# A change to a kernel

A Trainium2 kernel in Tile. Each change is traced through the code before it is run; then its result is given, and at the end why.

## The inputs

From the reference program:

~~~python
D_MODEL = 1024
BATCH = 1
SEQ = 2048
DEPTH = 1
POOL_WINDOWS = (2, 4, 8, 16)
POOL_GROUPS = len(POOL_WINDOWS)
POOL_GROUP_DIM = D_MODEL // 8
POOL_WIDTH = POOL_GROUPS * POOL_GROUP_DIM
HGRN_HEAD_DIM = 128
HGRN_HEADS = D_MODEL // HGRN_HEAD_DIM
HGRN_WIDTH = HGRN_HEADS * HGRN_HEAD_DIM
CHUNK = 64
NORM_EPS = 1e-6
IN_SIZES = (POOL_WIDTH, POOL_WIDTH, HGRN_WIDTH, HGRN_WIDTH, HGRN_WIDTH, HGRN_WIDTH, D_MODEL, D_MODEL)
IN_WIDTH = sum(IN_SIZES)
kernel_name = "hybrid_pool_hgrn2_gated_block"
_drawn_inputs = setup_inputs
def setup_inputs(seed: int = 0) -> dict:
    key = jax.random.key(seed)
    ks = jax.random.split(key, 16)
    L, D = DEPTH, D_MODEL
    nrm = jax.random.normal
    return {
        "x": nrm(ks[0], (BATCH, SEQ, D), jnp.float32),
        "c": nrm(ks[1], (BATCH, D), jnp.float32),
        "w_ada": nrm(ks[2], (L, D, 3 * D), jnp.float32) * (0.5 * D ** -0.5),
        "b_ada": nrm(ks[3], (L, 3 * D), jnp.float32) * 0.02,
        "g_pre": 1.0 + 0.02 * nrm(ks[4], (L, D), jnp.float32),
        "g_post": 1.0 + 0.02 * nrm(ks[5], (L, D), jnp.float32),
        "w_in": nrm(ks[6], (L, D, IN_WIDTH), jnp.float32) * D ** -0.5,
        "pool_w": nrm(ks[7], (L, POOL_GROUPS, POOL_GROUP_DIM, POOL_GROUP_DIM), jnp.float32) * POOL_GROUP_DIM ** -0.5,
        "pool_scale": 1.0 + 0.02 * nrm(ks[8], (L, POOL_WIDTH), jnp.float32),
        "lb_logits": nrm(ks[9], (L, HGRN_WIDTH), jnp.float32),
        "hgrn_norm_g": 1.0 + 0.02 * nrm(ks[10], (L, HGRN_HEAD_DIM), jnp.float32),
        "w_pool_o": nrm(ks[11], (L, POOL_WIDTH, D), jnp.float32) * POOL_WIDTH ** -0.5,
        "w_hgrn_o": nrm(ks[12], (L, HGRN_WIDTH, D), jnp.float32) * HGRN_WIDTH ** -0.5,
        "w_out": nrm(ks[13], (L, D, D), jnp.float32) * D ** -0.5,
    }
def setup_inputs(seed=0):
    import zlib
    import numpy as np
    out = dict(_drawn_inputs(seed))
    spreads = {}
    factors = {'g_pre': 6.838, 'g_post': 22.411, 'pool_scale': 26.62, 'hgrn_norm_g': 64.0}
    for name, (base, spread) in spreads.items():
        noise = np.random.default_rng([zlib.crc32(name.encode()), seed]).standard_normal(out[name].shape)
        drawn = base * np.exp(spread * noise) if base else spread * noise
        out[name] = __import__('jax').numpy.asarray(drawn.astype(out[name].dtype))
    for name, factor in factors.items():
        out[name] = (out[name] * factor).astype(out[name].dtype)
    return out
~~~

## The kernel

This version passes the check below.

~~~python
from contextlib import ExitStack
import numpy as np
import concourse.bass as bass
import concourse.tile as tile
from concourse import mybir
from concourse._compat import with_exitstack
F32 = mybir.dt.float32
F32R = mybir.dt.float32r
BF16 = mybir.dt.bfloat16
U8 = mybir.dt.uint8
I32 = mybir.dt.int32
AF = mybir.ActivationFunctionType
ALU = mybir.AluOpType
AX = mybir.AxisListType
MUL, ADD, SUB, MAX, MIN = ALU.mult, ALU.add, ALU.subtract, ALU.max, ALU.min
P = 128
SEQ = 2048
D = 1024
T = 512
NT = T // P
NPASS = SEQ // T
KT = D // P
NH = 8
NG = 4
WINDOWS = (2, 4, 8, 16)
HALO = 16
EPS = 1e-6
O_PV, O_PG, O_Q, O_F, O_I, O_G, O_MP, O_MH = 0, 512, 1024, 2048, 3072, 4096, 5120, 6144
LOOK = 3
MASK_W = P + 7 * 64
LAG = 2
def _constants():
    s = np.arange(P)[:, None]
    t = np.arange(P)[None, :]
    def odd(h):
        return np.array([i for i in range(P) if (i // h) % 2 == 1])
    cols = []
    def add(full, idx):
        m = full[:, idx] if idx is not None else full
        cols.append(m)
    add((s <= t) & (s // 2 == t // 2), None)
    add((s // 4 == t // 4) & (s % 4 < 2), odd(2))
    for h in (4, 16):
        add((s // (2 * h) == t // (2 * h)) & (s % (2 * h) < h), odd(h))
        b = (s // (4 * h) == t // (4 * h))
        add(b & (s % (4 * h) >= h) & (s % (4 * h) < 2 * h), odd(2 * h))
        add(b & (s % (4 * h) < h), odd(2 * h))
    mask = np.concatenate(cols, axis=1).astype(np.int32)
    cnt = np.ones((P, NG * HALO), np.float32)
    for g, w in enumerate(WINDOWS):
        for i in range(HALO):
            cnt[:, g * HALO + i] = 1.0 / min(i + 1, w)
    return {"ident": np.eye(P, dtype=np.float32), "mask": mask, "icnt": cnt}
@with_exitstack
def tile_block(ctx: ExitStack, tc: tile.TileContext, x, c, w_ada, b_ada, g_pre, g_post, w_in,
               pool_w, pool_scale, lb_logits, hgrn_norm_g, w_pool_o, w_hgrn_o, w_out,
               ident_d, mask_d, icnt_d, out):
    nc = tc.nc
    V, A, G, PE = nc.vector, nc.scalar, nc.gpsimd, nc.tensor
    x, out = x[0], out[0]
    w_ada, w_in = w_ada[0], w_in[0]
    w_pool_o, w_hgrn_o, w_out, pool_w = w_pool_o[0], w_hgrn_o[0], w_out[0], pool_w[0]
    cst = ctx.enter_context(tc.tile_pool(name="cst", bufs=1))
    wp = ctx.enter_context(tc.tile_pool(name="wp", bufs=LOOK))
    hp = ctx.enter_context(tc.tile_pool(name="hp", bufs=1))
    xp = ctx.enter_context(tc.tile_pool(name="xp", bufs=4))
    ap_ = ctx.enter_context(tc.tile_pool(name="ap", bufs=19))
    vp = ctx.enter_context(tc.tile_pool(name="vp", bufs=8))
    qp = ctx.enter_context(tc.tile_pool(name="qp", bufs=5))
    sp = ctx.enter_context(tc.tile_pool(name="sp", bufs=8))
    pj = ctx.enter_context(tc.tile_pool(name="pj", bufs=4, space=bass.MemoryType.PSUM))
    ph = ctx.enter_context(tc.tile_pool(name="ph", bufs=1, space=bass.MemoryType.PSUM))
    px = ctx.enter_context(tc.tile_pool(name="px", bufs=2, space=bass.MemoryType.PSUM))
    def atile(name, dt=F32):
        return ap_.tile([P, T], dt, tag="a", name=name)
    ident = cst.tile([P, P], F32, name="ident")
    nc.sync.dma_start(ident, ident_d)
    rows = ap_.tile([P, T], F32, tag="a", name="rows")[0:48, 0:P]
    G.memset(rows, 0.0)
    r0 = 0
    idx = {}
    for nm, src, n in (("c", c[0:1, :], 8), ("bsh", b_ada[0:1, 0:D], 8), ("bsc", b_ada[0:1, D:2 * D], 8),
                       ("gpre", g_pre[0:1, :], 8), ("lb", lb_logits[0:1, :], 8),
                       ("psc", pool_scale[0:1, :], 4), ("ng", hgrn_norm_g[0:1, :], 1)):
        nc.sync.dma_start(rows[r0:r0 + n, :], src.rearrange("o (r k) -> (o r) k", k=P))
        idx[nm] = (r0, r0 + n)
        r0 += n
    mask = cst.tile([P, MASK_W], U8, name="mask")
    icnt = cst.tile([P, NG * HALO], F32, name="icnt")
    def const_setup():
        for o, w in ((0, T), (T, MASK_W - T)):
            mi = ap_.tile([P, T], I32, tag="a", name=f"mask_i{o}")
            nc.sync.dma_start(mi[:, 0:w], mask_d[:, o:o + w])
            G.tensor_copy(mask[:, o:o + w], mi[:, 0:w])
        nc.sync.dma_start(icnt, icnt_d)
    pst = px.tile([P, T], F32, tag="px", name="pst")
    PE.transpose(pst[:, 0:48], rows, ident[0:48, 0:48])
    vec = cst.tile([P, 48], F32, name="vec")
    V.tensor_copy(vec, pst[:, 0:48])
    def col(nm, i=None):
        a, b = idx[nm]
        return vec[:, a:b] if i is None else vec[:, a + i:a + i + 1]
    small = cst.tile([P, 64], F32, name="small")
    lbe, lbr, lbp = small[:, 0:8], small[:, 8:16], small[:, 16:24]
    lb, oml, cact = small[:, 24:32], small[:, 32:40], small[:, 40:48]
    csg = small[:, 48:56]
    V.tensor_tensor(lbe, col("lb"), col("lb"), op=SUB)
    A.activation(lbe, lbe, AF.Exp)
    V.reciprocal(lbr, lbe)
    V.tensor_tensor(lbp, lbe, lbr, op=MUL)
    V.tensor_tensor(lb, lbp, lbp, op=SUB)
    V.tensor_scalar(lb, lb, 0.0, 1.0, op0=MAX, op1=MIN)
    V.tensor_scalar(oml, lb, -1.0, 1.0, op0=MUL, op1=ADD)
    A.activation(csg, col("c"), AF.Sigmoid)
    V.tensor_tensor(cact, col("c"), csg, op=MUL)
    mh = cst.tile([P, 8], F32, name="mh")
    G.memset(mh, -0.5)
    ko = "(k p) n -> p k n"
    units = []
    def u_in(o, w=P):
        units.append((w_in[:, o:o + w].rearrange(ko, p=P), KT, w))
    def u_rows(src, q, o):
        units.append((src[q * 256:(q + 1) * 256, o:o + 512].rearrange(ko, p=P), 2, 512))
    prepped = {}
    state = {"next": 0, "use": 0}
    def prep():
        i = state["next"]
        if i >= len(units):
            return
        state["next"] = i + 1
        src, nk, w = units[i]
        raw = wp.tile([P, 1024], F32, tag="wraw", name=f"wraw{i}")
        n = nk * w
        nc.sync.dma_start(raw[:, 0:n].rearrange("p (k n) -> p k n", n=w), src)
        hi = wp.tile([P, 1024], F32R, tag="whi", name=f"whi{i}")
        A.copy(hi[:, 0:n], raw[:, 0:n])
        lo = wp.tile([P, 1024], F32R, tag="wlo", name=f"wlo{i}")
        V.tensor_tensor(lo[:, 0:n], raw[:, 0:n], hi[:, 0:n].bitcast(F32), op=SUB)
        prepped[i] = (hi, lo)
    def take():
        i = state["use"]
        state["use"] = i + 1
        while state["next"] < min(i + LOOK, len(units)):
            prep()
        return prepped.pop(i)
    def mm(o, l, r, start, stop):
        PE.matmul(o, lhsT=l, rhs=r, start=start, stop=stop)
    def proj(rhs, nk, name):
        hi, lo = take()
        ps = pj.tile([P, T], F32, tag="pj", name=name)
        for k in range(nk):
            wh, wl = hi[:, k * P:(k + 1) * P], lo[:, k * P:(k + 1) * P]
            rh, rl = rhs[k]
            mm(ps, wh, rh, k == 0, False)
            mm(ps, wh, rl, False, False)
            mm(ps, wl, rh, False, k == nk - 1)
        return ps
    def split(src32, hi, lo):
        A.copy(hi, src32)
        V.tensor_tensor(lo, src32, hi.bitcast(F32), op=SUB)
    psa = ph.tile([P, T], F32, tag="ph", name="psa")
    shv = cst.tile([P, 8], F32, name="shv")
    scv = cst.tile([P, 8], F32, name="scv")
    onec = cst.tile([P, 1], F32, name="onec")
    G.memset(onec, 1.0)
    def ada_load(q):
        parts = []
        for w in range(2):
            for k2 in range(4):
                wa = atile(f"wa{q}_{w}_{k2}")
                o = w * D + q * 256
                nc.sync.dma_start(wa.rearrange("p (k n) -> p k n", n=256),
                                  w_ada[k2 * 256:(k2 + 1) * 256, o:o + 256].rearrange(ko, p=P))
                parts.append(wa)
        return parts
    def ada_cols(q, parts):
        acc = atile(f"acc{q}")
        psr = px.tile([P, T], F32, tag="px", name=f"psr{q}")
        def src(w, kk):
            return parts[w * 4 + kk // 2][:, (kk % 2) * 256:(kk % 2 + 1) * 256]
        for kk in range(KT):
            mm(psr[0:1, 0:256], cact[:, kk:kk + 1], src(0, kk), kk == 0, kk == KT - 1)
        row = acc[0:1, 256:512]
        A.copy(row, psr[0:1, 0:256])
        a = acc[:, 0:256]
        V.tensor_scalar(a, src(1, 0), cact[:, 0:1], None, op0=MUL)
        for kk in range(1, KT):
            V.scalar_tensor_tensor(a, src(1, kk), cact[:, kk:kk + 1], a, op0=MUL, op1=ADD)
        for i in range(2):
            cc = q * 2 + i
            mm(psa[:, cc:cc + 1], row[:, i * P:(i + 1) * P], onec[0:1, :], True, True)
            mm(psa[:, 8 + cc:9 + cc], a[:, i * P:(i + 1) * P], onec, True, True)
        sl = slice(q * 2, q * 2 + 2)
        V.tensor_tensor(shv[:, sl], psa[:, sl], col("bsh")[:, sl], op=ADD)
        V.tensor_tensor(scv[:, sl], psa[:, 8 + q * 2:10 + q * 2], col("bsc")[:, sl], op=ADD)
        V.scalar_tensor_tensor(scv[:, sl], scv[:, sl], 1.0, col("gpre")[:, sl], op0=ADD, op1=MUL)
    pwh = cst.tile([P, NG * P], F32R, name="pwh")
    pwl = cst.tile([P, NG * P], F32R, name="pwl")
    def poolw_setup():
        pw = atile("pw_raw")
        nc.sync.dma_start(pw.rearrange("p (g d) -> p g d", d=P), pool_w.rearrange("g c d -> c g d"))
        split(pw, pwh, pwl)
    gg = cst.tile([P, D], F32, name="gg")
    def gate_setup():
        ones = atile("ones")[:, 0:P]
        G.memset(ones, 1.0)
        acc = xp.tile([P, D], F32, tag="x", name="gacc")
        for kk in range(KT):
            wa = wp.tile([P, 1024], F32, tag="wraw", name=f"wg{kk}")
            nc.sync.dma_start(wa, w_ada[kk * P:(kk + 1) * P, 2 * D:3 * D])
            if kk == 0:
                V.tensor_scalar(acc, wa, cact[:, 0:1], None, op0=MUL)
            else:
                V.scalar_tensor_tensor(acc, wa, cact[:, kk:kk + 1], acc, op0=MUL, op1=ADD)
        bg = xp.tile([P, D], F32, tag="x", name="bg")
        nc.sync.dma_start(bg, b_ada[0:1, 2 * D:3 * D].broadcast_to([P, D]))
        nc.sync.dma_start(gg, g_post[0:1, :].broadcast_to([P, D]))
        for n in range(2):
            sl = slice(n * 512, (n + 1) * 512)
            pg = px.tile([P, T], F32, tag="px", name=f"pgate{n}")
            mm(pg, ones, acc[:, sl], True, True)
            V.tensor_tensor(bg[:, sl], pg, bg[:, sl], op=ADD)
        V.tensor_tensor(gg, gg, bg, op=MUL)
    S = [cst.tile([P, P], F32, name=f"S{h}") for h in range(NH)]
    for h in range(NH):
        G.memset(S[h], 0.0)
    PT = [cst.tile([P, NT, P], F32, name=f"PT{i}") for i in range(2)]
    for i in range(2):
        G.memset(PT[i], 0.0)
    halo = cst.tile([P, NG, HALO], F32, name="halo")
    G.memset(halo, 0.0)
    def v2(ap, n):
        return ap.rearrange("p (a b) -> p a b", b=n)
    def v4(ap, n):
        return ap.rearrange("p (c a b) -> p c a b", c=NT, b=n)
    def bc(ap, n):
        return ap.unsqueeze(2).broadcast_to([P, ap.shape[1], n])
    def bc4(ap, n):
        q = ap.rearrange("p (c a) -> p c a", c=NT)
        return q.unsqueeze(3).broadcast_to([P, NT, q.shape[2], n])
    def tt(o, a, b, op=MUL, e=None):
        (e or V).tensor_tensor(o, a, b, op=op)
    def f_job(p, h, cx):
        n = f"{p}_{h}"
        ps = proj(cx["hT"], KT, "psf" + n)
        F = atile("F" + n)
        A.activation(F, ps, AF.Sigmoid)
        A.activation(F, F, AF.Identity, bias=lb[:, h:h + 1], scale=oml[:, h:h + 1])
        V.tensor_scalar(F, F, 1e-30, None, op0=MAX)
        K = atile("K" + n)
        A.activation(K, F, AF.Identity, bias=1.0, scale=-1.0)
        KP = atile("KP" + n)
        f1, k1, kp1 = v2(F, 2), v2(K, 2), v2(KP, 2)
        A.copy(kp1[:, :, 0], k1[:, :, 0])
        V.reciprocal(kp1[:, :, 1], f1[:, :, 1])
        A.activation(kp1[:, :, 1], kp1[:, :, 1], AF.Identity, bias=-1.0, scale=1.0)
        TT = atile("TT" + n)
        Tb = {1: F}
        o = 0
        for hh in (1, 2, 4, 8, 16, 32, 64):
            w = T // (2 * hh)
            a = v2(Tb[hh], 2)
            Tb[2 * hh] = TT[:, o:o + w]
            o += w
            tt(Tb[2 * hh], a[:, :, 0], a[:, :, 1])
        cx["hd"][h] = {"F": F, "K": K, "KP": KP, "Tb": Tb}
    def q_job(p, h, cx):
        n = f"{p}_{h}"
        ps = proj(cx["hT"], KT, "psq" + n)
        sg = atile("sq" + n)
        A.activation(sg, ps, AF.Sigmoid)
        QR = qp.tile([P, NT, 192], F32, tag="qr", name="QR" + n)
        tt(QR[:, :, 0:P], ps.rearrange("p (c t) -> p c t", t=P), sg.rearrange("p (c t) -> p c t", t=P))
        cx["hd"][h]["QR"] = QR
        active.append(hgrn(p, h, cx))
    def g_job(p, h, cx):
        n = f"{p}_{h}"
        ps = proj(cx["hT"], KT, "psg" + n)
        sg = atile("sgg" + n)
        A.activation(sg, ps, AF.Sigmoid)
        tt(sg, ps, sg)
        cx["hd"][h]["sg"] = sg
    def v_job(p, grp, q, cx):
        if q == 0:
            cx["psV"] = [pj.tile([P, T], F32, tag="pj", name=f"psV{p}_{grp}_{t}") for t in range(NT)]
        pss = cx["psV"]
        hi, lo = take()
        for k2 in range(2):
            k = 2 * q + k2
            wh, wl = hi[:, k2 * 512:(k2 + 1) * 512], lo[:, k2 * 512:(k2 + 1) * 512]
            for t in range(NT):
                xh, xl = cx["hT"][k][0][:, t * P:(t + 1) * P], cx["hT"][k][1][:, t * P:(t + 1) * P]
                mm(pss[t], xh, wh, k == 0, False)
                mm(pss[t], xh, wl, False, False)
                mm(pss[t], xl, wh, False, k == KT - 1)
        if q == 3:
            for t in range(NT):
                vt = vp.tile([P, T], F32, tag="v", name=f"V{p}_{grp}_{t}")
                A.copy(vt, pss[t])
                cx["V"][grp, t] = vt
    def hgrn(p, h, cx):
        n = f"{p}_{h}"
        pt = PT[h % 2]
        hd = cx["hd"][h]
        F, K, KP, Tb, QR = hd["F"], hd["K"], hd["KP"], hd["Tb"], hd["QR"]
        def te(hh, i):
            return v2(Tb[hh], 2)[:, :, i]
        def vv(cc):
            return cx["V"][h // 4, cc][:, (h % 4) * P:(h % 4 + 1) * P]
        def kup(hh):
            a = v2(K, 2 * hh)[:, :, 0:hh]
            tt(a, a, bc(te(hh, 1), hh))
        def qup(hh):
            a = v2(Q, 2 * hh)[:, :, hh:2 * hh]
            tt(a, a, bc(te(hh, 0), hh))
        moff = [0]
        def put(dst, src, w):
            m = mask[:, moff[0]:moff[0] + w]
            if len(dst.shape) == 3:
                m = m.unsqueeze(1).broadcast_to([P, NT, w])
            else:
                b = dst.shape[3]
                m = m.rearrange("p (a b) -> p a b", b=b).unsqueeze(1).broadcast_to([P, NT, w // b, b])
                src = src.rearrange("p c (a b) -> p c a b", b=b)
            V.copy_predicated(dst, m, src)
            moff[0] += w
        def pview(hh):
            return pt.rearrange("p c (a b) -> p c a b", b=2 * hh)[:, :, :, hh:2 * hh]
        q1 = QR[:, :, 0:P]
        Q = atile("Q" + n)
        fc = v4(F, 2)
        q1v = q1.rearrange("p c (a b) -> p c a b", b=2)
        tt(q1v[:, :, :, 1], q1v[:, :, :, 1], fc[:, :, :, 1])
        tt(v4(Q, 2), q1v, bc4(te(1, 0), 2))
        f4 = v4(F, 4)
        r2 = QR[:, :, P:192].rearrange("p c (a b) -> p c a b", b=2)
        q2 = v4(Q, 4)[:, :, :, 2:4]
        tt(r2, q2, f4[:, :, :, 1:2].broadcast_to([P, NT, 32, 2]))
        tt(q2, r2, f4[:, :, :, 0:1].broadcast_to([P, NT, 32, 2]))
        kup(1)
        kup(2)
        yield
        s1 = ph.tile([P, NT, 256], F32, tag="ph", name="sA" + n)
        for cc in range(NT):
            mm(s1[:, cc, 0:192], KP[:, cc * P:(cc + 1) * P], QR[:, cc, :], True, True)
        put(pt, s1[:, :, 0:P], P)
        put(pview(2), s1[:, :, P:192], 64)
        def build(hh):
            X = qp.tile([P, NT, 192], F32, tag="qr", name=f"X{hh}_{n}")
            def xv(i, b):
                return X[:, :, i * 64:(i + 1) * 64].rearrange("p c (a b) -> p c a b", b=b)
            A.copy(xv(0, hh), v4(Q, 2 * hh)[:, :, :, hh:2 * hh])
            qup(hh)
            qo = v4(Q, 4 * hh)[:, :, :, 2 * hh:4 * hh]
            A.copy(xv(1, 2 * hh), qo)
            tq = Tb[hh].rearrange("p (a b) -> p a b", b=4)
            tt(xv(2, 2 * hh), qo, bc4(tq[:, :, 1], 2 * hh))
            tt(qo, xv(2, 2 * hh), bc4(tq[:, :, 0], 2 * hh))
            return X
        X = build(4)
        yield
        for hh in (4, 16):
            s2 = ph.tile([P, NT, 256], F32, tag="ph", name=f"s{hh}_{n}")
            for cc in range(NT):
                mm(s2[:, cc, 0:192], K[:, cc * P:(cc + 1) * P], X[:, cc, :], True, True)
            if hh == 4:
                X = build(16)
            put(pview(hh), s2[:, :, 0:64], 64)
            put(pview(2 * hh), s2[:, :, 64:128], 64)
            put(pview(2 * hh), s2[:, :, 128:192], 64)
            kup(hh)
            kup(2 * hh)
            yield
        s3 = ph.tile([P, NT, 256], F32, tag="ph", name="s64" + n)
        for cc in range(NT):
            mm(s3[0:64, cc, 0:64], K[:, cc * P:cc * P + 64], Q[:, cc * P + 64:(cc + 1) * P], True, True)
        A.copy(pt[0:64, :, 64:128], s3[0:64, :, 0:64])
        kup(64)
        qup(64)
        yield
        pk = px.tile([P, T], F32, tag="px", name="pk" + n)
        for cc in range(NT):
            PE.transpose(pk[:, cc * P:(cc + 1) * P], K[:, cc * P:(cc + 1) * P], ident)
        KS = atile("KS" + n)
        A.copy(KS, pk)
        yield
        pd = px.tile([P, NT, P], F32, tag="px", name="pd" + n)
        for cc in range(NT):
            mm(pd[:, cc, :], KS[:, cc * P:(cc + 1) * P], vv(cc), True, True)
        SC = atile("SC" + n)
        sts = [S[h]]
        for cc in range(NT):
            nxt = SC[:, cc * P:(cc + 1) * P]
            V.scalar_tensor_tensor(nxt, sts[-1], Tb[128][:, cc:cc + 1], pd[:, cc, :], op0=MUL, op1=ADD)
            sts.append(nxt)
        yield
        po = px.tile([P, NT, P], F32, tag="px", name="po" + n)
        for cc in range(NT):
            mm(po[:, cc, :], pt[:, cc, :], vv(cc), True, False)
            mm(po[:, cc, :], Q[:, cc * P:(cc + 1) * P], sts[cc], False, True)
        A.copy(S[h], sts[NT])
        ss = sp.tile([P, NT], F32, tag="ss", name="ss" + n)
        for cc in range(NT):
            junk = sp.tile([P, D], BF16, tag="jx", name=f"junk{cc}_{n}", bufs=1)
            A.activation(junk[:, 0:P], po[:, cc, :], AF.Square, accum_out=ss[:, cc:cc + 1])
        G.tensor_scalar(ss, ss, 1.0 / P, EPS, op0=MUL, op1=ADD)
        tt(ss, ss, mh[:, 0:NT], op=ALU.pow, e=G)
        on = atile("on" + n)
        for cc in range(NT):
            A.activation(on[:, cc * P:(cc + 1) * P], po[:, cc, :], AF.Copy, scale=ss[:, cc:cc + 1])
        yield
        pot = px.tile([P, T], F32, tag="px", name="pot" + n)
        for cc in range(NT):
            PE.transpose(pot[:, cc * P:(cc + 1) * P], on[:, cc * P:(cc + 1) * P], ident)
        og = atile("og" + n)
        V.scalar_tensor_tensor(og, pot, col("ng"), hd["sg"], op0=MUL, op1=MUL)
        gh = hp.tile([P, T], F32R, tag=f"gh{h}", name="gh" + n)
        gl = hp.tile([P, T], F32R, tag=f"gl{h}", name="gl" + n)
        split(og, gh, gl)
        cx["gH"][h] = (gh, gl)
        yield
    def pv_job(p, g, cx):
        n = f"{p}_{g}"
        w = WINDOWS[g]
        ps = proj(cx["hT"], KT, "pspv" + n)
        PV = qp.tile([P, HALO + T], F32, tag="qr", name="PV" + n)
        A.copy(PV[:, 0:HALO], halo[:, g, :])
        A.copy(PV[:, HALO:], ps)
        A.copy(halo[:, g, :], PV[:, T:T + HALO])
        cur, lo = PV, 0
        sh = 1
        while sh < w:
            nx = qp.tile([P, HALO + T], F32, tag="qr", name=f"W{sh}_{n}")
            lo += sh
            tt(nx[:, lo:], cur[:, lo:], cur[:, lo - sh:HALO + T - sh], op=ADD, e=G)
            cur = nx
            sh *= 2
        pm = atile("pm" + n)
        V.scalar_tensor_tensor(pm, cur[:, HALO:], 1.0 / w, PV[:, HALO:], op0=MUL, op1=SUB)
        if p == 0:
            e0 = pm[:, 0:HALO]
            tt(e0, cur[:, HALO:2 * HALO], icnt[:, g * HALO:(g + 1) * HALO])
            tt(e0, e0, PV[:, HALO:2 * HALO], op=SUB)
        pmh, pml = atile("pmh" + n, F32R), atile("pml" + n, F32R)
        split(pm, pmh, pml)
        cx["pm"][g] = (pmh, pml)
    def pg_job(p, g, cx):
        n = f"{p}_{g}"
        ps = proj(cx["hT"], KT, "pspg" + n)
        sg = atile("spg" + n)
        A.activation(sg, ps, AF.Sigmoid)
        tt(sg, ps, sg)
        active.append(pool_gen(p, g, cx, sg))
    def pool_gen(p, g, cx, sg):
        n = f"{p}_{g}"
        pw = px.tile([P, T], F32, tag="px", name="pw" + n)
        wh, wl = pwh[:, g * P:(g + 1) * P], pwl[:, g * P:(g + 1) * P]
        mm(pw, wh, cx["pm"][g][0], True, False)
        mm(pw, wh, cx["pm"][g][1], False, False)
        mm(pw, wl, cx["pm"][g][0], False, True)
        og = atile("pog" + n)
        V.scalar_tensor_tensor(og, pw, col("psc", g), sg, op0=MUL, op1=MUL)
        gh = hp.tile([P, T], F32R, tag=f"ph{g}", name="ph" + n)
        gl = hp.tile([P, T], F32R, tag=f"pl{g}", name="pl" + n)
        split(og, gh, gl)
        cx["gP"][g] = (gh, gl)
        yield
    def gate_job(p, j, w, cx):
        n = f"{p}_{j}_{w}"
        ps = proj(cx["hT"], KT, "psm" + n)
        a = atile("sm" + n)
        A.activation(a, ps, AF.Sigmoid)
        cx["sm"][j, w] = a
    def a_job(p, j, cx):
        ps = proj([cx["gP"][g] for g in range(NG)], NG, f"psA{p}_{j}")
        a = cx["sm"][j, 0]
        tt(a, ps, a)
    def b_job(p, j, cx):
        n = f"{p}_{j}"
        ps = proj([cx["gH"][h] for h in range(NH)], KT, "psB" + n)
        a, b = cx["sm"][j, 0], cx["sm"][j, 1]
        tt(b, ps, b)
        tt(a, a, b, op=ADD)
        m_h = atile("mgh" + n, F32R)
        m_l = vp.tile([P, T], F32R, tag="v", name="mgl" + n)
        split(a, m_h, m_l)
        cx["mg"].append((m_h, m_l))
    def x_in(p, cx):
        for t in range(NT):
            xt = xp.tile([P, D], F32, tag="x", name=f"x{p}_{t}")
            nc.sync.dma_start(xt, x[p * T + t * P:p * T + (t + 1) * P, :])
            ss = sp.tile([P, 1], F32, tag="xss", name=f"xss{p}_{t}")
            jx = sp.tile([P, D], BF16, tag="jx", name=f"jx{p}_{t}", bufs=1)
            A.activation(jx, xt, AF.Square, accum_out=ss)
            G.tensor_scalar(ss, ss, 1.0 / D, EPS, op0=MUL, op1=ADD)
            tt(ss, ss, mh[:, 0:1], op=ALU.pow, e=G)
            V.tensor_scalar(xt, xt, ss, None, op0=MUL)
            cx["x"].append(xt)
    def h_in(p, k, cx):
        pt_ = px.tile([P, T], F32, tag="px", name=f"xT{p}_{k}")
        for t in range(NT):
            PE.transpose(pt_[:, t * P:(t + 1) * P], cx["x"][t][:, k * P:(k + 1) * P], ident)
        hh = hp.tile([P, T], F32R, tag=f"hh{k}", name=f"hh{p}_{k}")
        hl = hp.tile([P, T], F32R, tag=f"hl{k}", name=f"hl{p}_{k}")
        h32 = atile(f"h32_{p}_{k}")
        A.activation(h32, pt_, AF.Identity, bias=shv[:, k:k + 1], scale=scv[:, k:k + 1])
        split(h32, hh, hl)
        cx["hT"].append((hh, hl))
    def y_job(p, nn, q, cx):
        if q == 0:
            cx["psY"] = [pj.tile([P, T], F32, tag="pj", name=f"psy{p}_{nn}_{t}") for t in range(NT)]
        pss = cx["psY"]
        hi, lo = take()
        last = p == NPASS - 1
        order = [(k2, t) for k2 in range(2) for t in range(NT)]
        if q == 3:
            order = [(k2, t) for t in range(NT) for k2 in range(2)]
        for k2, t in order:
            k = 2 * q + k2
            wh, wl = hi[:, k2 * 512:(k2 + 1) * 512], lo[:, k2 * 512:(k2 + 1) * 512]
            mh_, ml_ = cx["mg"][k][0][:, t * P:(t + 1) * P], cx["mg"][k][1][:, t * P:(t + 1) * P]
            mm(pss[t], mh_, wh, k == 0, False)
            mm(pss[t], mh_, wl, False, False)
            mm(pss[t], ml_, wh, False, k == KT - 1)
        if q < 3:
            return
        sl = slice(nn * 512, (nn + 1) * 512)
        for t in range(NT):
            if nn == 0:
                cx["yss"].append(sp.tile([P, 2], F32, tag="yss", name=f"yss{p}_{t}"))
            rs = cx["yss"][t]
            jy = sp.tile([P, D], BF16, tag="jx", name=f"jy{p}_{nn}_{t}", bufs=1)
            A.activation(jy[:, 0:T], pss[t], AF.Square, scale=1.0 / 32, accum_out=rs[:, nn:nn + 1])
            y = atile(f"y{p}_{nn}_{t}")
            tt(y, pss[t], gg[:, sl])
            cx["y"][t, nn] = y
            if nn == 0:
                continue
            r = rs[:, 0:1]
            G.tensor_scalar(r, r, rs[:, 1:2], EPS, op0=ADD, op1=ADD)
            tt(r, r, mh[:, 0:1], op=ALU.pow, e=G)
            rows_ = slice(p * T + t * P, p * T + (t + 1) * P)
            for n2 in (0, 1):
                s2 = slice(n2 * 512, (n2 + 1) * 512)
                y = cx["y"][t, n2]
                if last:
                    xr = cx["xr"][t][:, s2]
                else:
                    xr = atile(f"xr{p}_{t}_{n2}")
                    nc.sync.dma_start(xr, x[rows_, s2])
                if last and n2 == 0:
                    A.activation(y, y, AF.Copy, scale=r)
                    tt(xr, y, xr, op=ADD, e=G)
                else:
                    V.scalar_tensor_tensor(xr, y, r, xr, op0=MUL, op1=ADD)
                nc.sync.dma_start(out[rows_, s2], xr)
    def xr_in(p, cx):
        cx["xr"] = []
        for t in range(NT):
            xr = xp.tile([P, D], F32, tag="x", name=f"xl{p}_{t}")
            nc.sync.dma_start(xr, x[p * T + t * P:p * T + (t + 1) * P, :])
            cx["xr"].append(xr)
    active = []
    plan = []
    def job(fn, *args):
        plan.append((fn, args))
    cxs = [{"hd": {}, "V": {}, "gH": {}, "gP": {}, "pm": {}, "sm": {}, "mg": [], "x": [], "hT": [], "y": {},
            "yss": []} for _ in range(NPASS)]
    for p in range(NPASS):
        cx = cxs[p]
        def vgrp(grp):
            for q in range(4):
                u_rows(w_in[:, O_I:O_I + D], q, grp * 512)
                job(v_job, p, grp, q, cx)
        def pool(i):
            g = i // 2
            u_in((O_PV if i % 2 == 0 else O_PG) + g * P)
            job(pv_job if i % 2 == 0 else pg_job, p, g, cx)
        vgrp(0)
        for h in range(NH):
            for o, fn in ((O_F, f_job), (O_Q, q_job), (O_G, g_job)):
                u_in(o + h * P)
                job(fn, p, h, cx)
            pool(h)
            if h == 3:
                vgrp(1)
        hq = list(range(KT)) if p + 1 < NPASS else []
        def hk():
            if hq:
                plan.append((h_in, (p + 1, hq.pop(0), cxs[p + 1])))
        for j in range(KT + LAG):
            if j < KT:
                for w, o in ((0, O_MP), (1, O_MH)):
                    u_in(o + j * P)
                    job(gate_job, p, j, w, cx)
            if j >= LAG:
                i = j - LAG
                units.append((w_pool_o[:, i * P:(i + 1) * P].rearrange(ko, p=P), NG, P))
                job(a_job, p, i, cx)
                if j >= KT - 1:
                    hk()
                units.append((w_hgrn_o[:, i * P:(i + 1) * P].rearrange(ko, p=P), KT, P))
                job(b_job, p, i, cx)
                if j >= KT - 1:
                    hk()
            if j == LAG + 1:
                plan.append((x_in, (p + 1, cxs[p + 1])) if p + 1 < NPASS else (xr_in, (p, cx)))
        for nn in range(2):
            for q in range(4):
                u_rows(w_out, q, nn * 512)
                job(y_job, p, nn, q, cx)
                hk()
    x_in(0, cxs[0])
    parts = {0: ada_load(0)}
    prep()
    parts[1] = ada_load(1)
    n_jobs = 0
    for fn, args in plan:
        if n_jobs < 4 and fn is v_job:
            q = n_jobs
            ada_cols(q, parts.pop(q))
            for k in (2 * q, 2 * q + 1):
                h_in(0, k, cxs[0])
            if q < 2:
                prep()
                parts[q + 2] = ada_load(q + 2)
        fn(*args)
        if fn in (x_in, xr_in, h_in):
            continue
        n_jobs += 1
        if n_jobs == 4:
            const_setup()
            poolw_setup()
        for g in list(active):
            try:
                next(g)
            except StopIteration:
                active.remove(g)
        if n_jobs == 24:
            gate_setup()
    assert not active or all(next(g, None) is None for g in active)
_INS = ["x", "c", "w_ada", "b_ada", "g_pre", "g_post", "w_in", "pool_w", "pool_scale", "lb_logits",
        "hgrn_norm_g", "w_pool_o", "w_hgrn_o", "w_out"]
def kernel(**inputs):
    import concourse.bacc as _bacc
    from concourse.bass_utils import run_bass_kernel_spmd as _run
    nc = _bacc.Bacc("TRN2", target_bir_lowering=False, num_devices=1, dynamic_dma_scratch_size=1024)
    arrays, args = {}, []
    feed = {k: np.ascontiguousarray(inputs[k]) for k in _INS}
    feed.update(_constants())
    for name, a in feed.items():
        arrays[f"in_{name}_dram"] = a
        args.append(nc.dram_tensor(f"in_{name}_dram", a.shape, mybir.dt.from_np(a.dtype), kind="ExternalInput").ap())
    args.append(nc.dram_tensor("out_0_dram", (1, SEQ, D), F32, kind="ExternalOutput").ap())
    with tile.TileContext(nc) as tc:
        tile_block(tc, *args)
    r = _run(nc, [arrays], core_ids=[0])
    return r.results[0]["out_0_dram"]
~~~

## The check

Each version is built for the chip and then run in the instruction-level simulator with its race detector on. The run must end, and the outputs must be finite and agree with the reference within bounds. A version can fail by a data race, a semaphore race, a deadlock, NaN or inf, wrong values, a read of memory that it has not written, or a refusal by the build. The simulator fills memory that was never written with NaN and refuses most reads of bytes that still belong to an earlier tile. Tile gives a tile its slot at its first write; tiles of one tag take their slots in the order in which the code first writes them, while other ready work may be reordered; a deadlock over slots is found when the kernel is built. The race detector takes semaphore waits and drains, with what follows from them, as order. Queue order serves between TensorE's matmuls and transposes, except in the row-tile case below; on another engine it does not order a compute instruction's write after an earlier compute instruction's read, whatever the distance. It also counts as data races, when nothing orders them, two engines on one PSUM bank and 32-partition quadrant, reads included; two matmuls from different row tiles of one tiling mode into one bank and quadrant; and two Pool instructions in which different Q7 cores both read or both write the same 16 partitions, the cores being counted from each operand's start partition. A wait on an engine's compute instruction covers its earlier compute instructions. Most reads of SBUF or PSUM bytes last written under another tensor's name are refused, padding included.

## Change 1, to the kernel above

~~~diff
--- before.py
+++ after.py
@@ -167,7 +167,10 @@
         parts = []
         for w in range(2):
             for k2 in range(4):
-                wa = atile(f"wa{q}_{w}_{k2}")
+                if q == 2:
+                    wa = vp.tile([P, T], F32, tag="v", name=f"wa{q}_{w}_{k2}")
+                else:
+                    wa = atile(f"wa{q}_{w}_{k2}")
                 o = w * D + q * 256
                 nc.sync.dma_start(wa.rearrange("p (k n) -> p k n", n=256),
                                   w_ada[k2 * 256:(k2 + 1) * 256, o:o + 256].rearrange(ko, p=P))
@@ -213,14 +216,15 @@
             else:
                 V.scalar_tensor_tensor(acc, wa, cact[:, kk:kk + 1], acc, op0=MUL, op1=ADD)
         bg = xp.tile([P, D], F32, tag="x", name="bg")
+        gp = xp.tile([P, D], F32, tag="x", name="gp")
         nc.sync.dma_start(bg, b_ada[0:1, 2 * D:3 * D].broadcast_to([P, D]))
-        nc.sync.dma_start(gg, g_post[0:1, :].broadcast_to([P, D]))
+        nc.sync.dma_start(gp, g_post[0:1, :].broadcast_to([P, D]))
         for n in range(2):
             sl = slice(n * 512, (n + 1) * 512)
             pg = px.tile([P, T], F32, tag="px", name=f"pgate{n}")
             mm(pg, ones, acc[:, sl], True, True)
             V.tensor_tensor(bg[:, sl], pg, bg[:, sl], op=ADD)
-        V.tensor_tensor(gg, gg, bg, op=MUL)
+        V.tensor_tensor(gg, gp, bg, op=MUL)
     S = [cst.tile([P, P], F32, name=f"S{h}") for h in range(NH)]
     for h in range(NH):
         G.memset(S[h], 0.0)
@@ -371,6 +375,8 @@
             kup(hh)
             kup(2 * hh)
             yield
+            if hh == 4:
+                yield
         s3 = ph.tile([P, NT, 256], F32, tag="ph", name="s64" + n)
         for cc in range(NT):
             mm(s3[0:64, cc, 0:64], K[:, cc * P:cc * P + 64], Q[:, cc * P + 64:(cc + 1) * P], True, True)
@@ -548,7 +554,7 @@
                 else:
                     xr = atile(f"xr{p}_{t}_{n2}")
                     nc.sync.dma_start(xr, x[rows_, s2])
-                if last and n2 == 0:
+                if last and n2 == 0 and t % 2 == 0:
                     A.activation(y, y, AF.Copy, scale=r)
                     tt(xr, y, xr, op=ADD, e=G)
                 else:
@@ -611,9 +617,10 @@
                 job(y_job, p, nn, q, cx)
                 hk()
     x_in(0, cxs[0])
-    parts = {0: ada_load(0)}
-    prep()
-    parts[1] = ada_load(1)
+    parts = {}
+    for q in range(3):
+        parts[q] = ada_load(q)
+        prep()
     n_jobs = 0
     for fn, args in plan:
         if n_jobs < 4 and fn is v_job:
@@ -621,9 +628,8 @@
             ada_cols(q, parts.pop(q))
             for k in (2 * q, 2 * q + 1):
                 h_in(0, k, cxs[0])
-            if q < 2:
-                prep()
-                parts[q + 2] = ada_load(q + 2)
+            if q == 0:
+                parts[3] = ada_load(3)
         fn(*args)
         if fn in (x_in, xr_in, h_in):
             continue
~~~

### Trace

1. Hunks in diff order.
 - `ada_load`: the eight `wa2_*` tiles move from tag `a` (19 slots) to pool `vp`, tag `v` (8 slots), same `[P, T]` F32 shape.
 - `gate_setup`: a new tile `gp`, tag `x` (4 slots), receives `g_post`; `gg` is now written only by the final multiply.
 - `hgrn`: one extra `yield` after the `hh == 4` trip. It touches the timing of `PT[h % 2]` and tags `ph`, `px`, `a`, `qr`, `v`, plus the Python dict `cx["gH"]`.
 - `y_job`: in the last pass with `n2 == 0`, odd `t` now takes the Vector path.
 - Startup: `ada_load(0..2)` alternate with three `prep()` calls.
 - Plan loop: no `prep()` there, and `ada_load(3)` is issued after job 0's `h_in` calls.

2. Tag `v` at startup. Eight `wa2` tiles fill eight slots. Their readers are all in `ada_cols(2, ...)`, run before the third `v_job`. The next `v` writers are `A.copy(vt, pss[t])` under `q == 3`, in the fourth `v_job`. Does any `vt` first write precede a `wa2` read? No: `ada_cols(2)` is written before it. Each tile is filled by its own DMA over all 512 columns: `p (k n)` with k=2, n=256. The Vector and fp32 matmul reads in `src(w, kk)` are ordinary SBUF reads. This closes.

3. Tag `a` at startup. `rows` takes 1, `wa0` 8, `wa1` 8, giving 17 of 19. `rows` is last read by `PE.transpose(pst[:, 0:48], rows, ...)`, written earlier, so it can free. Then `acc0` makes 17 and frees with `wa0`; `h32_0_0` and `h32_0_1` each add one to `wa1`. `ada_load(3)` adds eight: `wa1` + `wa3` = 16. `ada_cols(1)` adds `acc1` = 17. Later, `parts.pop(q)` finds keys 1, 2 and 3 all set. Never above 19.

4. Tags `wraw`, `whi`, `wlo` have 3 slots each. Three `prep()` calls give `next` = 3 and fill them. At `take()` i=0 the loop bound is min(3, ...), so there is no prep. At i=1 the bound is 4: unit 3 is prepped, needing unit 0's slots. Unit 0's `hi`, `lo` were read by the first `v_job`, already written in code. At i=2 unit 4 replaces unit 1, also consumed. Could the sync queue hold unit 3's DMA behind `wa3`'s DMAs in a circle? `wa3` waits for readers in `ada_cols(0)`, which need `wa0` and `cact`, both fed by earlier DMAs. No cycle.

5. `gp`. At `n_jobs == 24` tag `x` holds `gacc`, `bg`, `gp`: 3 of 4. The four `x0_t` tiles end at `h_in(0, 7)`, written before the fourth `v_job`. `x_in(1, ...)` comes at j == 3 of the gates, after `gg` is written. `gp` is fully written by the broadcast DMA before `V.tensor_tensor(gg, gp, bg, op=MUL)`. `gg` is fully written there, all 1024 columns, and first read in `y_job`. Both inputs and the output are SBUF, starting at partition 0. No space growth, since `xp` keeps four slots.

6. The extra `yield`: trips of one generator, with q_job at job time 0.
 - Now: t0 `Q`; t1 `sA` and `build(4)`; t2 `hh=4` and `build(16)`; t3 empty; t4 `hh=16`; t5 `s64`; t6 `pk`; t7 `pd`; t8 `po`; t9 `pot` and `cx["gH"]`; t10 ends.
 - Everything from `hh=16` on is one job later than before. `moff` is local to the generator and `hh` is still 4 at the test, so mask offsets are unchanged: 128, 192, then three of 64 per trip, ending at 576 = MASK_W.

7. `PT` sharing. Head h+2 uses the same `pt`. Heads are four jobs apart (f, q, g, pool), so its q_job is at t8 and its `put(pt, ...)` at t9. Head h reads `pt[:, cc, :]` at t8. Is the read still written first? Yes, by exactly one job. Across `vgrp(1)` the distance grows by four. Tile then adds the write-after-read order from program order. At a pass boundary the gap is far larger. This closes with one job of margin.

8. `cx["gH"][7]`. From head 7's q_job at 0: g 1, pool 2, gates j=0 at 3, 4, j=1 at 5, 6, j=2 at 7, 8, `a_job(0)` at 9, `b_job(0)` at 10. Generators step after `fn(*args)`. `gH[7]` is set in the step after `a_job(0)`, at t9; `b_job(0)` reads it at 10. No KeyError, no stale read. `x_in` does not step generators, and it first appears at j == 3. Zero jobs to spare, but correct.

9. V tiles. Head 7's `vv(cc)` is last read at t8; the first `mgl` in tag `v` is written in `b_job(0)` at 10. Head 3's last read of group 0 is at its t8, before any `mgl`. Pass p+1's V tiles need `mgl` slots whose last readers are the previous `y_job`s. No slot waits for a reader written later.

10. Tag `ph` has one slot (two banks). `sA`, `s4`, `s16` and `s64` are each written and fully read before the following `yield`; the empty step holds none. The `px` tiles are likewise local to a step. Interleaving two heads cannot hold the slot across a yield.

11. Tag `qr`, 5 slots. `X16` now lives t2 to t4. At t4 the next head's q_job writes its `QR`: 2 live. `pv_job` runs at that head's time 2 with its `X4` live, plus `PV`, `cur`, `nx`: 4. The older head is then at t6 with no X. At t2 the mms read `X4` before `build(16)` writes. The peak is 4 of 5.

12. Tag `a` in steady state, newest head A, then B four jobs older, C eight older.
 - At A's f_job: B holds K, TT, sgg, Q (4); C holds TT, sgg, Q, KS (4); `pmh`, `pml` 2. F, K, KP, TT bring 14, and C's SC 15. After releases: 13.
 - At q_job: sq 14; C's `on` 14; then A's `Q` 13, leaving 12 when F ends.
 - At g_job: sgg 13, C's `og` 14, leaving 10.
 - At the pool job: `pm`, `pmh`, `pml` over 8, or `spg` over 10: about 12 at most.
 - After head 7: times 3 to 8 add six `sm` tiles while B and A drain, peak 10.
 - At j=7 six `sm` tiles, five `mgh` and one new give 12, one more with `h32`.
 - In `y_job`: eight `mgh`, four old `y`, then up to four new `y` and `xr` (in program order each earlier t has released its own) stay below 19.
 - At `n_jobs == 24` head 3 is at t6, so `ones` meets a nearly empty tag.

13. `y_job`, last pass. For t = 1, 3 and `n2 == 0` the code runs `V.scalar_tensor_tensor(xr, y, r, xr, op0=MUL, op1=ADD)`: y*r + xr, the same value as the scale-then-add path. `r` is a `[P, 1]` fp32 column completed by the Pool pow and tracked by Tile. `y`, `xr` and `r` are SBUF at partition 0, so no quadrant mismatch arises. For t = 0, 2 the old path remains. The output DMA follows each in program order, and `xr` was loaded by `xr_in` in full.

14. Weighing. No hunk changes arithmetic beyond an equivalent form. The tightest access is `b_job(0)` reading `cx["gH"][7]`, set one job earlier at t9; the next is `put(pt, ...)` of head h+2 at t9 against the `po` reads at t8. The first closes by `for g in list(active): next(g)` running after `fn`, the second by head h+2's q_job coming at t8, so that its `put` comes one job after the `po` reads. Slot counts for `a`, `v`, `x`, `qr`, `wraw` all fit. The forecast is that the version passes.

Verdict before the run: it passes the check (chance of passing: 93 in 100).

### Result

The version passed the check.

## Why change 1 passed

A near version deadlocked:

~~~text
DeadlockException: Deadlock detected!
Tile xT0_1_298 (needed by I-299, InstMatmult from kernel.py::508) is waiting for a slot of tag 'px' of pool 'px' (bufs=2); all of that tag's slots are held by psr0_262, xT0_0_287.
Tile wa3_1_3_259 (needed by I-260, InstDMACopy from kernel.py::175) is waiting for a slot of tag 'a' of pool 'ap' (bufs=19); all of that tag's slots are held by wa0_1_0_187, wa0_1_1_189, wa0_1_2_191, wa0_1_3_193, wa1_0_0_201, wa1_0_1_203, wa1_0_2_205, wa1_0_3_207, wa1_1_0_209, wa1_1_1_211, wa1_1_2_213, wa1_1_3_215, wa3_0_0_245, wa3_0_1_247, wa3_0_2_249, wa3_0_3_251, wa3_1_0_253, wa3_1_1_255, wa3_1_2_257.
[cut]
~~~

From that version to this one:

~~~diff
--- before.py
+++ after.py
@@ -619,8 +619,7 @@
     x_in(0, cxs[0])
     parts = {}
-    for q in range(4):
+    for q in range(3):
         parts[q] = ada_load(q)
-        if q < LOOK:
-            prep()
+        prep()
     n_jobs = 0
     for fn, args in plan:
@@ -630,4 +629,6 @@
             for k in (2 * q, 2 * q + 1):
                 h_in(0, k, cxs[0])
+            if q == 0:
+                parts[3] = ada_load(3)
         fn(*args)
         if fn in (x_in, xr_in, h_in):
~~~

The fragile place is tag `a` (19 slots) at startup. Tiles of one tag get slots in the order in which the code first writes them. `if q == 0: parts[3] = ada_load(3)` stands after `ada_cols(0, ...)` and two `h_in` calls. The order is therefore `wa0` (8), `wa1` (8), `acc0`, `h32_0_0`, `h32_0_1`, then `wa3`. With `rows` released, the first five items need at most 16 + 1 + 2 = 19 slots. Every reader of `wa0` can then run, and `wa3` takes the slots that come free.

The near version wrote all four loads before the loop. Its message shows the 19 slots held by four `wa0_1_*`, eight `wa1_*` and seven `wa3_*`, with `wa3_1_3` waiting. The `wa0_0_*` tiles had gone, since their matmuls write `psr0`, not `acc0`. The `wa0_1_*` tiles are read by Vector operations that write `acc0`, whose first write comes behind `wa3_1_3`. That closes the cycle, two slots short: one for `wa3_1_3` and one for `acc0` behind it. `psr0` stays held because `A.copy(row, psr0)` also writes `acc0`. `xT0_0` likely stays because `h32_0_0` is queued behind too.

The order rule is the one the check states; the message gives the holders. Moving `wa2` to tag `v` alone did not suffice.

On a chip. No chip run of this version is shown, and a pass in the simulator leaves that open.

The trace in hindsight. The forecast was right. Step 3 decided it: it counts `acc0` and both `h32` tiles before `wa3` and stays within 19. Step 4 asks about a circle through `wa3` but lists only `wa0` and `cact` as needs of the `ada_cols(0)` readers; the slot of `acc0`, on which the near version stuck, is missing there and supplied only by step 3's order. Step 14 names `cx["gH"][7]` and `PT` as tightest; the recount agrees with t9 against job 10 and t8 against t9, but the startup order had no spare slot if no `wa0` tile had yet been released. The pass settles the doubts about the extra `yield`, for the simulator only. No step rested on left-out lines.

To carry over. When loads are prefetched earlier into a shared tag, list the tag's first writes in code order and check that the scratch tile which the consumers of the oldest loads must write (`acc0` here) comes before the load that exhausts the slots.
